# A change to a kernel

A Trainium2 kernel in raw Bass for eight cores. Each change is traced through the code before it is run; then its result is given, and at the end why.

## The inputs

From the reference program:

~~~python
D_MODEL = 1024
BATCH = 8
SEQ = 2048
DEPTH = 1
DEC_BATCH = 128
DEC_SEQ = 4
PAST_LEN = 16384
PAGE_SIZE = 128
MIX_WIDTH = D_MODEL
CONV_CH = MIX_WIDTH // 2
CONV_GROUPS = 8
MLP_CH = MIX_WIDTH - CONV_CH
MLP_HEADS = 8
MLP_HEAD_DIM = MLP_CH // MLP_HEADS
CONV_K = 3
CHUNK = 128
EPS = 1e-6
PROJ_WIDTH = 4 * CONV_CH + 3 * MLP_CH
kernel_name = "hybrid_shortconv_chunkmlp_adaln_step"
def setup_inputs(seed: int = 0) -> dict:
    key = jax.random.key(seed)
    ks = jax.random.split(key, 20)
    f = jnp.float32
    nrm = lambda k, shape: jax.random.normal(k, shape, f)
    inputs = {
        "x_prompt": nrm(ks[0], (BATCH, SEQ, D_MODEL)),
        "x_sample": nrm(ks[1], (DEC_BATCH, DEC_SEQ, D_MODEL)),
        "state_conv": nrm(ks[2], (DEPTH, DEC_BATCH, CONV_K - 1, CONV_CH)),
        "c_prompt": nrm(ks[3], (BATCH, D_MODEL)),
        "c_sample": nrm(ks[4], (DEC_BATCH, D_MODEL)),
        "w_ada": nrm(ks[5], (DEPTH, D_MODEL, 3 * D_MODEL)) * (0.5 * D_MODEL ** -0.5),
        "b_ada": nrm(ks[6], (DEPTH, 3 * D_MODEL)) * 0.02,
        "g_norm": 1.0 + 0.02 * nrm(ks[7], (DEPTH, D_MODEL)),
        "w_in": nrm(ks[8], (DEPTH, D_MODEL, PROJ_WIDTH)) * D_MODEL ** -0.5,
        "conv_w": nrm(ks[9], (DEPTH, CONV_K, CONV_CH)) * CONV_K ** -0.5,
        "g_v": 1.0 + 0.02 * nrm(ks[10], (DEPTH, MLP_CH)),
        "b_v": 0.02 * nrm(ks[11], (DEPTH, MLP_CH)),
        "w_s": nrm(ks[12], (DEPTH, MLP_HEADS, CHUNK, CHUNK)) * CHUNK ** -0.5,
        "b_s": 1.0 + 0.02 * nrm(ks[13], (DEPTH, MLP_HEADS, CHUNK)),
        "w_out": nrm(ks[14], (DEPTH, MIX_WIDTH, D_MODEL)) * MIX_WIDTH ** -0.5,
        "g_final": 1.0 + 0.02 * nrm(ks[15], (D_MODEL,)),
    }
    return inputs
~~~

## The kernel

This version passes the check below. Parts that the changes do not touch are left out, as marked.

~~~python
import numpy as np
import concourse.bass as bass
import concourse.mybir as mybir
from concourse.bass_utils import run_bass_kernel_spmd
F32 = mybir.dt.float32
BF16 = mybir.dt.bfloat16
ALU = mybir.AluOpType
AF = mybir.ActivationFunctionType
EPS = 1e-6
NCORES = 8
D = 1024
SEQ = 2048
NSAMP = 64
NPV = 44
NH = 4
NT = (4, 4, 3, 3, 2)
NB = len(NT)
SB = 2
T0 = (0, 4, 8, 11, 14)
NP = tuple(128 * n for n in NT)
N = tuple(NP[b] + (NSAMP if b == SB else 0) for b in range(NB))
NTS = tuple(NT[b] + (b == SB) for b in range(NB))
def is_smp(b, i):
    return b == SB and i == NT[b]
def rows_of(b, i):
    return NSAMP if is_smp(b, i) else 128
TILE = {}
# ... lines 28 to 30 left out
PT = {}
# ... lines 32 to 34 left out
XA_BUF = {(0, 0): (0, "p", 1), (0, 1): (1, "p", 1), (0, 2): (2, "p", 1), (0, 3): (3, "p", 1),
# ... lines 36 to 38 left out
XA_OLD = {(2, 2): (2, 0), (2, 3): (2, 1), (3, 0): (2, 2), (3, 1): (2, 3), (3, 2): (3, 0), (4, 0): (3, 1), (4, 1): (3, 2)}
XA_LAST = {0: (0, 5), 1: (1, 4)}
HT_COPY = {(0, 0): ("dve", 1), (0, 1): ("dve", 2), (0, 2): ("dve", 3), (0, 3): ("dve", 4),
           (1, 0): ("dve", 5), (1, 1): ("act", 1), (1, 2): ("dve", 6), (1, 3): ("act", 2)}
NE = 8
EVICT = [(b, m) for j in range(2) for b in range(2) for m in range(4 * j, 4 * j + 4)]
EVICT_AT = {key: (("act", "dve")[n % 2], n // 2 + 1) for n, key in enumerate(EVICT)}
CONV = [(0, 0), (0, 1), (1, 0), (0, 2), (1, 1), (1, 2), (0, 3), (1, 3)]
NAHEAD = 5
CONV_AT = {key: n + 1 for n, key in enumerate(CONV)}
HALO_AT = {key: n + 1 for n, key in enumerate([(b, j) for b, j in CONV if b == 1]
                                              + [(b, j) for b in range(2, NB) for j in range(4)])}
MOD = {}
# ... lines 52 to 57 left out
def bank_order():
    out = [("T", b, i) for b in range(2) for i in range(4)] + [("ada",)]
    out += [("P", b, m) for b, m in EVICT[:9]] + [("bs",)] + [("P", b, m) for b, m in EVICT[9:]]
    out += [("V", 0, i) for i in range(4)]
# ... lines 62 to 98 left out
BANKS = bank_order()
NRING = len(EVICT) + 1
N_EARLY = 9 + NRING
BANK_NO, BANK_USE, BANK_OLD = {}, {}, {}
_old = {}
for _n, _key in enumerate(BANKS):
    _i = _n % 8 if _n < 9 else 1 + (_n - 9) % 7 if _n < N_EARLY else (_n - N_EARLY + 1 + NRING % 7) % 8
    BANK_NO[_key] = _i
    BANK_USE[_key] = BANK_USE[_old[_i]] + 1 if _i in _old else 1
    BANK_OLD[_key] = _old.get(_i)
    _old[_i] = _key
NTMP = 9
TMPS = tmp_order()
TMP_AT = {key: n for n, key in enumerate(TMPS)}
def build_nc():
    nc = bass.Bass("TRN2", target_bir_lowering=False)
    def din(name, shape):
        return nc.dram_tensor(name, list(shape), F32, kind="ExternalInput").ap()
    def dout(name, shape):
        return nc.dram_tensor(name, list(shape), F32, kind="ExternalOutput").ap()
# ... lines 119 to 142 left out
    def sb(name, shape, dtype):
        size = 2 if dtype == BF16 else 4
        for s in shape[1:]:
            size *= s
        off = place["at"]
        place["at"] = off + (size + 63) // 64 * 64
        assert place["at"] <= nc.sbuf_top, name
        return nc.alloc_sbuf_tensor_at(name, list(shape), dtype, offset=off)
# ... lines 151 to 156 left out
    NXN = 4
# ... lines 158 to 171 left out
    Wblk = sb("Wblk", [64, 8, 16, 4], BF16)
    ident = sb("ident", [128, 128], BF16)
    c_sb = sb("c_sb", [128, 136], F32)
    silucT = sb("silucT", [128, 8, 17], BF16)
# ... lines 176 to 221 left out
    banks = [nc.alloc_psum_tensor(f"pb{i}", [128, 512], F32) for i in range(8)]
    def cw(j, t):
        return pv[:, 24 + 3 * j + t:25 + 3 * j + t]
    def gvT(j):
        return pv[:, 36 + j:37 + j]
    def bvT(j):
        return pv[:, 40 + j:41 + j]
    def wsl(m, k):
        return wh[:, k // 4, m, k % 4, :] if m < NH else win_bf[:, m - NH, k, :]
    def s4(ap):
        return ap.rearrange("p (s i) -> p s i", i=4)
    def st_x(b, i):
        n, p = 2 * TILE[(b, i)], rows_of(b, i)
        return stat[0:p, n:n + 1], stat[0:p, n + 1:n + 2]
    def st_c(b, i):
        n = 40 + 2 * TILE[(b, i)]
        r = slice(64, 128) if is_smp(b, i) else slice(0, 128)
        return stat[:, n:n + 1], stat[:, n + 1:n + 2], r
    def st_v(g, p):
        return (stat[0:p, 80 + 16 * g:88 + 16 * g].rearrange("p (t c) -> p t c", c=2),
                stat[0:p, 88 + 16 * g:92 + 16 * g], stat[0:p, 92 + 16 * g:96 + 16 * g])
    def st_end(i):
        return stat[:, 180 + 4 * i:184 + 4 * i]
    def x_rows(b, i):
        return x_s[0:64, :] if is_smp(b, i) else x_p[(T0[b] + i) * 128:(T0[b] + i + 1) * 128, :]
    S = {}
    def sems(*names):
        for n in names:
            S[n] = nc.alloc_semaphore(name=n)
    sems(*[f"full{i}" for i in range(8)])
    sems("adam", "mu_act", "mu_dve", "ev_act", "ev_dve", "sh", "shb", "csb")
    sems("siluc", "sq", "ht_act", "bsT", "mod_act", "t1", "c1", "sgA", "vn", "vz", "sgG", "csq", "n1")
    sems("xn", "ht_dve", "bsp", "lgx", "ssH", "bsc", "ada", "mod_dve", "halo", "s", "tap1", "tap0", "bc", "vst", "vag",
         "vrs", "vnm", "tU", "mb", "bias2", "smp", "gate", "cg", "cr", "c2", "c3", "ncs", "ncp", "eg", "er", "e3")
    sems("consts", "ident", "sel", "xe", "xp", "spH", "ones", "wt", "wblk", "yA", "vp", "vS1", "vS2", "yG", "cp", "n2", "e2", "ep")
    sems("l_c", "l_pv", "l_bs", "l_st", "l_wsb", "l_bg", "l_gf", "l_gv", "l_bv", "l_wt", "l_gh0", "l_gh1", "l_gs",
         "o_nvs", "o_ncs", "o_ncp", "o_e0", "o_e1")
    sems(*[f"l_xp{i}" for i in range(8)], "l_xq0", "l_xq1", "l_xs0", "l_xs1", *[f"l_xc{i}" for i in range(3)], *[f"o_y{i}" for i in range(3)],
         *[f"l_ht{i}" for i in range(4)], *[f"l_ada{i}" for i in range(8)], *[f"l_adb{i}" for i in range(8)], "l_adg0", "l_adg1", "l_wh0", "l_wh1",
         *[f"l_win{i}" for i in range(NH // 2, 12)], "l_wv0", "l_wv1", "l_wv2", "l_wv3", "l_wo0", "l_wo1")
    def at(b, j):
        return 4 * b + j + 1
    def cat(b, j):
        return CONV_AT[(b, j)] if b < 2 else 4 * b + j + 1
    def bank(key):
        n = BANK_NO[key]
        return banks[n], S[f"full{n}"], BANK_USE[key]
    def emptied(key):
        kind, rest = key[0], key[1:]
        if kind == "T":
            eng, n = HT_COPY[rest]
            return S["ht_" + eng], n
        if kind == "P":
            b, m = rest
            if (b, m) in EVICT_AT:
                eng, n = EVICT_AT[(b, m)]
                return S["ev_" + eng], n
            if m < 16:
                return S[("t1", "s", "bc", "sgA")[m % 4]], cat(b, m // 4)
            return S[("tU", "sgG")[m % 2]], at(b, (m - 16) // 2)
        if kind == "V":
            return (S["vz"], 1) if is_smp(*rest) else (S["vn"], PT[rest] + 1)
        if kind == "C":
            b, i, n = rest
            return (S["eg"], 2 * i + n + 1) if b == NB - 1 else (S["cg"], TILE[(b, i)] + 1)
        return {"bs": (S["bsT"], 1), "ada": (S["csb"], 1), "bias2": (S["bias2"], 1),
                "gate": (S["gate"], 1), "M": (S["mb"], at(*rest) if len(rest) > 1 else 0)}[kind]
    def tmp(key):
        return tmpb[TMP_AT[key] % NTMP]
    def tmp_free(key):
        n = TMP_AT[key] - NTMP
        if n < 0:
            return None
        kind, rest = TMPS[n][0], TMPS[n][1:]
        if kind == "px":
            return S["smp"], 2 * rest[0] + 2
        if kind == "vz":
            return S["vS1"], 1
        if kind in ("t1", "c1", "c2", "sgA"):
            return S[{"t1": "s", "c1": "bc", "c2": "yA", "sgA": "yA"}[kind]], cat(*rest)
        return S[{"sgG": "tU", "tU": "yG", "mb": "yG"}[kind]], at(*rest)
    def tensor_program(pe):
        taken = []
        def take(key):
            n = len(taken)
            assert BANKS[n] == key, (BANKS[n], key)
            taken.append(key)
            if BANK_OLD[key]:
                pe.wait_ge(*emptied(BANK_OLD[key]))
            return banks[BANK_NO[key]], S[f"full{BANK_NO[key]}"]
        def transposes(b, i):
            bk, full = take(("T", b, i))
            tv = bk.bitcast(BF16)[:].rearrange("p (k t) -> p k t", k=8)
            rn = xn[TILE[(b, i)] % NXN]
            pe.wait_ge(S["xn"], TILE[(b, i)] + 1)
            for k in range(8):
                ins = pe.transpose(out=tv[:, k, :], in_=rn[:, k * 128:(k + 1) * 128], identity=ident[:])
            ins.then_inc(full, 1)
        def scale_columns(bk, k):
            pe.wait_ge(S[f"l_ada{k}"], 16)
            if k > 0:
                pe.wait_ge(S["ada"], k)
            for kk in range(8):
                ins = pe.matmul(bk[:, 17 * k:17 * k + 17], lhsT=wada[k][:, kk, :], rhs=silucT[:, kk, :],
                                start=(kk == 0), stop=(kk == 7))
            ins.then_inc(S["adam"], 1)
        def shift_columns(bk, k):
            pe.wait_ge(S[f"l_adb{k}"], 16)
            if k == 0:
                pe.wait_ge(S["ada"], 8)
            col = 136 + 17 * k
            for kk in range(8):
                ins = pe.matmul(bk[:, col:col + 17], lhsT=wada[k][:, kk, :], rhs=silucT[:, kk, :],
                                start=(kk == 0), stop=(kk == 7))
            ins.then_inc(S["adam"], 1)
        def shift_products(bk, full, k):
            pe.wait_ge(S["shb"], k + 1)
            for m in range(NE):
                ins = pe.matmul(bk[:, 288 + 8 * m + k:289 + 8 * m + k], lhsT=wsl(m, k), rhs=shb[:, k:k + 1],
                                start=True, stop=True)
            if k == 7:
                ins.then_inc(full, 1)
        def slice_ready(b, k):
            eng, n = MOD[(b, k)]
            pe.wait_ge(S["mod_" + eng], n)
            if b == SB and k % 4 == 0:
                pe.wait_ge(S["smp"], 2 * (k // 4) + 2)
        def project(b, m):
            bk, full = take(("P", b, m))
            if b == 0 and m % 2 == 0:
                pe.wait_ge(S[f"l_win{m // 2}"], 16)
            early_tile = b < 2 and m < NE
            h = (hU if early_tile else hT)[b % 2]
            for k in range(8):
                if b > 0 and m == (0 if b > 1 else NE):
                    slice_ready(b, k)
                ins = pe.matmul(bk[:, 0:N[b]], lhsT=wsl(m, k), rhs=h[:, k, 0:N[b]], start=(k == 0), stop=(k == 7))
            ins.then_inc(full, 1)
        def project_slice(b, k):
            pe.wait_ge(S[("mu_dve", "mu_act")[b]], k + 1)
            for m in range(4 - b):
                bk, full = early[(b, m)]
                ins = pe.matmul(bk[:, 0:512], lhsT=wsl(m, k), rhs=hU[b][:, k, :], start=(k == 0), stop=(k == 7))
                if k == 7:
                    ins.then_inc(full, 1)
        def first_v_tiles():
            vt = [take(("V", 0, i)) for i in range(4)]
            for q in range(4):
                pe.wait_ge(S[f"l_wv{q}"], 16)
                for i in range(4):
                    for k in range(2 * q, 2 * q + 2):
                        if i == 0:
                            slice_ready(0, k)
                        ins = pe.matmul(vt[i][0][:, :], lhsT=hT[0][:, k, i * 128:(i + 1) * 128], rhs=wv_bf[:, k, :],
                                        start=(k == 0), stop=(k == 7))
                    if q == 3:
                        ins.then_inc(vt[i][1], 1)
                if q == 0:
                    shift_products(adb, adfull, 7)
        def v_tile(b, i):
            p = rows_of(b, i)
            bk, full = take(("V", b, i))
            for k in range(8):
                ins = pe.matmul(bk[0:p, :], lhsT=hT[b % 2][:, k, i * 128:i * 128 + p], rhs=wv_bf[:, k, :],
                                start=(k == 0), stop=(k == 7))
            ins.then_inc(full, 1)
        def mixing(b, j):
            bk, full = take(("M", b, j))
            for i in range(NTS[b]):
                if is_smp(b, i):
                    if j == 0:
                        pe.wait_ge(S["vz"], 2)
                        pe.wait_ge(S["wblk"], 3)
                elif j == 0:
                    pe.wait_ge(S["vn"], PT[(b, i)] + 1)
                for half in range(2):
                    h, p = 2 * j + half, slice(64 * half, 64 * half + 64)
                    if is_smp(b, i):
                        ins = pe.matmul(bk[p, NP[b]:N[b]], lhsT=vn_s[:, h * 64:(h + 1) * 64], rhs=Wblk[:, h, :, :],
                                        start=True, stop=True)
                    else:
                        ins = pe.matmul(bk[p, i * 128:(i + 1) * 128], lhsT=vn_bf[i][:, h * 64:(h + 1) * 64],
                                        rhs=Wt[:, h, :], start=True, stop=True)
            ins.then_inc(full, 1)
        def out_tile(b, i):
            r = slice(64, 128) if is_smp(b, i) else slice(0, 128)
            (b0, full0), (b1, full1) = take(("C", b, i, 0)), take(("C", b, i, 1))
            if (b, i) == (0, 0):
                pe.wait_ge(S["l_wo0"], 16)
                pe.wait_ge(S["l_wo1"], 16)
            if i == 0:
                pe.wait_ge(S["yA"], max(cat(b, jj) for jj in range(4)))
                pe.wait_ge(S["yG"], at(b, 2))
            for k in range(8):
                if i == 0 and k == 7:
                    pe.wait_ge(S["yG"], at(b, 3))
                lhsT = yT[b % 2][:, k, i * 128:i * 128 + rows_of(b, i)]
                ins0 = pe.matmul(b0[r, :], lhsT=lhsT, rhs=wout_bf[:, 0, k, :], start=(k == 0), stop=(k == 7))
                ins1 = pe.matmul(b1[r, :], lhsT=lhsT, rhs=wout_bf[:, 1, k, :], start=(k == 0), stop=(k == 7))
            ins0.then_inc(full0, 1)
            ins1.then_inc(full1, 1)
        def last_tiles():
            b = NB - 1
            acc = [take(("C", b, i, n)) for i in range(2) for n in range(2)]
            def step(q, k):
                i, n = q // 2, q % 2
                return pe.matmul(acc[q][0][:, :], lhsT=yT[b % 2][:, k, i * 128:(i + 1) * 128], rhs=wout_bf[:, n, k, :],
                                 start=(k == 0), stop=(k == 7))
            pe.wait_ge(S["yA"], at(b, 3))
            pe.wait_ge(S["yG"], at(b, 2))
            for q in range(2):
                for k in range(7):
                    step(q, k)
            pe.wait_ge(S["yG"], at(b, 3))
            for q in range(2):
                step(q, 7).then_inc(acc[q][1], 1)
            for q in range(2, 4):
                for k in range(8):
                    ins = step(q, k)
                ins.then_inc(acc[q][1], 1)
        pe.wait_ge(S["ident"], 2)
        for b in range(2):
            for i in range(4):
                transposes(b, i)
        pe.wait_ge(S["siluc"], 1)
        adb, adfull = take(("ada",))
        scale_columns(adb, 0)
        early = {}
        for b, m in EVICT[:7]:
            early[(b, m)] = take(("P", b, m))
        pe.wait_ge(S["l_wh0"], 16)
        for k in range(1, 7):
            scale_columns(adb, k)
            if k == 5:
                pe.wait_ge(S["l_wh1"], 16)
            project_slice(0, k - 1)
            project_slice(1, k - 1)
        project_slice(0, 6)
        scale_columns(adb, 7)
        project_slice(1, 6)
        project_slice(0, 7)
        project_slice(1, 7)
        project(1, 3)
        for k, (b, m) in enumerate(EVICT[8:16]):
            project(b, m)
            if k > 0:
                shift_products(adb, adfull, k - 1)
            shift_columns(adb, k)
            if k == 0:
                bk, full = take(("bs",))
                pe.wait_ge(S["sel"], 3)
                pe.wait_ge(S["bsp"], 5)
                for q in range(3):
                    ins = pe.matmul(bk[:, :], lhsT=sel, rhs=bs_p[q], start=(q == 0), stop=(q == 2))
                ins.then_inc(full, 1)
        first_v_tiles()
        for b in range(2):
            for m in range(8, 12):
                project(b, m)
        bk, full = take(("bias2",))
        pe.wait_ge(S["wt"], 1)
        pe.wait_ge(S["ones"], 1)
        for h in range(8):
            ins = pe.matmul(bk[64 * (h % 2):64 * (h % 2) + 64, (h // 2) * 128:(h // 2 + 1) * 128],
                            lhsT=ones_bf[:, 0:64], rhs=Wt[:, h, :], start=True, stop=True)
        ins.then_inc(full, 1)
        for b in range(2):
            for m in range(12, 16):
                project(b, m)
        for b in range(NB):
            last = b == NB - 1
            if b > 1:
                for j in range(4):
                    for m in range(4 * j, 4 * j + 4):
                        project(b, m)
                    if j == (1 if last else 2):
                        for i in range(NTS[b]):
                            v_tile(b, i)
            for j in range(4):
                project(b, 16 + 2 * j)
                project(b, 17 + 2 * j)
                mixing(b, j)
                if b == 0 and j == 2:
                    for i in range(4):
                        v_tile(1, i)
                if b > 0 and j < NTS[b - 1]:
                    out_tile(b - 1, j)
            if b == 0:
                pe.wait_ge(S["lgx"], 2)
                bk, full = take(("gate",))
                for n in range(2):
                    pe.wait_ge(S[f"l_adg{n}"], 16)
                for k in range(8):
                    for n in range(2):
                        ins = pe.matmul(bk[64 * n:64 * n + 64, :], lhsT=lgx[:, k, :], rhs=wadg[n][:, k, :],
                                        start=(k == 0), stop=(k == 7))
                ins.then_inc(full, 1)
        last_tiles()
    def scalar_program(act):
        squared = []
        def scratch_free(sem, v):
            if squared:
                act.wait_ge(*squared[-1])
            squared.append((S[sem], v))
        def square_x(b, i):
            p = rows_of(b, i)
            buf, queue, use = XA_BUF[(b, i)]
            act.wait_ge(S[f"l_x{queue}{buf}"], 16 * use)
            scratch_free("sq", TILE[(b, i)] + 1)
            act.activation(out=junk[0:p, :], in_=xa[buf][0:p, :], func=AF.Square,
                           accum_out=st_x(b, i)[0]).then_inc(S["sq"], 1)
        def ht_copy(b, i):
            bk, full, v = bank(("T", b, i))
            act.wait_ge(full, v)
            act.copy(out=hT[b % 2][:, :, i * 128:(i + 1) * 128],
                     in_=bk.bitcast(BF16)[:].rearrange("p (k t) -> p k t", k=8)).then_inc(S["ht_act"], 1)
        def modulate(b, k):
            h = hT[b % 2][:, k, 0:NP[b]]
            act.activation(out=h, in_=h, func=AF.Identity, scale=aT[:, k, 0:1],
                           bias=shT[:, k, 0:1]).then_inc(S["mod_act"], 1)
        def held(b, m):
            if (b, m) in EVICT_AT:
                eng, n = EVICT_AT[(b, m)]
                act.wait_ge(S["ev_" + eng], n)
                return kept[(b, m)]
            bk, full, v = bank(("P", b, m))
            act.wait_ge(full, v)
            return bk[:, 0:N[b]]
        def evict(b, m):
            bk, full, v = bank(("P", b, m))
            act.wait_ge(full, v)
            act.copy(out=kept[(b, m)], in_=bk[:, :]).then_inc(S["ev_act"], 1)
        def scale_only(k):
            act.wait_ge(S["ada"], k + 1)
            act.activation(out=hU[1][:, k, :], in_=hT[1][:, k, :], func=AF.Copy, scale=aT[:, k, 0:1]).then_inc(S["mu_act"], 1)
        def conv_h(b, j):
            h, t1 = held(b, 4 * j), tmp(("t1", b, j))[:, 0:N[b]]
            if tmp_free(("t1", b, j)):
                act.wait_ge(*tmp_free(("t1", b, j)))
            if b < 2 and 4 * j < NE:
                act.wait_ge(S["csb"], 1)
                act.activation(out=t1, in_=h, func=AF.Identity, bias=csb[:, 4 * j:4 * j + 1]).then_inc(S["t1"], 1)
            else:
                act.copy(out=t1, in_=h).then_inc(S["t1"], 1)
        def conv_c(b, j):
            c1 = tmp(("c1", b, j))
            if tmp_free(("c1", b, j)):
                act.wait_ge(*tmp_free(("c1", b, j)))
            act.wait_ge(S["s"], cat(b, j))
            ins = act.activation(out=c1[:, 0:NP[b]], in_=spad[j][:, 2:2 + NP[b]], func=AF.Copy, scale=cw(j, 2))
            if b == SB:
                ins = act.activation(out=s4(c1[:, NP[b]:N[b]]), in_=ssamp[j][:, :, 2:6], func=AF.Copy, scale=cw(j, 2))
            ins.then_inc(S["c1"], 1)
        def silu_a(b, j):
            m = 4 * j + 3
            z, sg = held(b, m), tmp(("sgA", b, j))[:, 0:N[b]]
            if tmp_free(("sgA", b, j)):
                act.wait_ge(*tmp_free(("sgA", b, j)))
            if b < 2 and m < NE:
                act.activation(out=sg, in_=z, func=AF.Silu, bias=csb[:, m:m + 1]).then_inc(S["sgA"], 1)
            else:
                act.activation(out=sg, in_=z, func=AF.Silu).then_inc(S["sgA"], 1)
        def silu_g(b, j):
            bk, full, v = bank(("P", b, 17 + 2 * j))
            act.wait_ge(full, v)
            if tmp_free(("sgG", b, j)):
                act.wait_ge(*tmp_free(("sgG", b, j)))
            act.activation(out=tmp(("sgG", b, j))[:, 0:N[b]], in_=bk[:, 0:N[b]], func=AF.Silu).then_inc(S["sgG"], 1)
        def scale_v(b, i):
            bk, full, v = bank(("V", b, i))
            g = b if b <= SB else b + 1
            _, rs, nm = st_v(g, 128)
            act.wait_ge(S["vnm"], g + 1)
            if i == 0 and b > 0:
                _, mfull, mv = bank(("M", b - 1, 3))
                act.wait_ge(mfull, mv)
            act.activation(out=vn_bf[i][:, :], in_=bk[:, :], func=AF.Identity, bias=nm[:, i:i + 1],
                           scale=rs[:, i:i + 1]).then_inc(S["vn"], 1)
        def scale_v_sample():
            bk, full, v = bank(("V", SB, NT[SB]))
            _, rs, nm = st_v(SB + 1, 64)
            vz = tmp(("vz",))
            act.wait_ge(S["vnm"], SB + 2)
            act.wait_ge(*tmp_free(("vz",)))
            act.activation(out=vz[0:64, :], in_=bk[0:64, :], func=AF.Identity, bias=nm[:, 0:1],
                           scale=rs[:, 0:1]).then_inc(S["vz"], 1)
            act.wait_ge(S["vz"], 1)
            act.copy(out=vn_s[:, :], in_=vz[0:64, :]).then_inc(S["vz"], 1)
        def square_c(b, i):
            ss, _, r = st_c(b, i)
            act.wait_ge(S["cr"], TILE[(b, i)] + 1)
            scratch_free("csq", TILE[(b, i)] + 1)
            act.activation(out=junk[r, :], in_=ob[TILE[(b, i)] % 3][r, :], func=AF.Square,
                           accum_out=ss[r, :]).then_inc(S["csq"], 1)
        def square_end(i, n0, n1):
            o = ob[TILE[(NB - 1, i)] % 3][:, n0:n1]
            act.wait_ge(S["er"], 1 if i == 0 else 2 + n0 // 512)
            scratch_free("csq", TILE[(NB - 1, 0)] + (1 if i == 0 else 2 + n0 // 512))
            act.activation(out=junk[:, n0:n1], in_=o, func=AF.Square, scale=D ** -0.5,
                           accum_out=st_end(i)[:, n0 // 512:n0 // 512 + 1]).then_inc(S["csq"], 1)
        def scale_old(b, i):
            _, rs, _ = st_c(b, i)
            o = ob[TILE[(b, i)] % 3]
            act.wait_ge(S["cp"], TILE[(b, i)] + 1)
            act.activation(out=o[:, :], in_=o[:, :], func=AF.Copy, scale=rs).then_inc(S["n1"], 1)
        act.wait_ge(S["l_c"], 16)
        act.activation(out=silucT[:].rearrange("p k j -> p (k j)"), in_=c_sb[:], func=AF.Silu).then_inc(S["siluc"], 1)
        for b in range(2):
            for i in range(4):
                square_x(b, i)
        ht_copy(1, 1)
        ht_copy(1, 3)
        act.wait_ge(S["ht_act"], 2)
        act.wait_ge(S["ht_dve"], 6)
        for k in range(8):
            scale_only(k)
        for n in range(0, 10, 2):
            evict(*EVICT[n])
        bk, full, v = bank(("bs",))
        act.wait_ge(full, v)
        act.copy(out=bsT[:].rearrange("p j t -> p (j t)"), in_=bk[:, :]).then_inc(S["bsT"], 1)
        for k in range(8):
            if k in (2, 4, 6):
                evict(*EVICT[8 + k])
            act.wait_ge(S["sh"], k + 1)
            modulate(1, k)
        act.wait_ge(S["l_pv"], 16)
        for n, (b, j) in enumerate(CONV):
# ... lines 650 to 702 left out
    def vector_program(dve):
# ... lines 704 to 716 left out
        def ht_copy(b, i):
            bk, full, v = bank(("T", b, i))
            dve.wait_ge(full, v)
            dve.tensor_copy(out=hT[b % 2][:, :, i * 128:(i + 1) * 128],
                            in_=bk.bitcast(BF16)[:].rearrange("p (k t) -> p k t", k=8)).then_inc(S["ht_dve"], 1)
        def held(b, m):
            if (b, m) in EVICT_AT:
                eng, n = EVICT_AT[(b, m)]
                dve.wait_ge(S["ev_" + eng], n)
                return kept[(b, m)]
            bk, full, v = bank(("P", b, m))
            dve.wait_ge(full, v)
            return bk
        def evict(b, m):
            bk, full, v = bank(("P", b, m))
            dve.wait_ge(full, v)
            dve.tensor_copy(out=kept[(b, m)], in_=bk[:, :]).then_inc(S["ev_dve"], 1)
        def scale_vectors(k):
            bk = bank(("ada",))[0]
            dve.wait_ge(S["adam"], k + 1)
            dve.tensor_scalar(out=aT[:, k, :], in0=bk[:, 17 * k:17 * k + 17], scalar1=bsc[:, k:k + 1],
                              scalar2=gT[:, k:k + 1], op0=ALU.add, op1=ALU.mult).then_inc(S["ada"], 1)
            dve.wait_ge(S["ada"], k + 1)
            dve.tensor_scalar(out=hU[0][:, k, :], in0=hT[0][:, k, :], scalar1=aT[:, k, 0:1], scalar2=None,
                              op0=ALU.mult).then_inc(S["mu_dve"], 1)
        def shift_vectors(k):
            bk = bank(("ada",))[0]
            dve.wait_ge(S["adam"], 9 + k)
            dve.tensor_scalar(out=shT[:, k, :], in0=bk[:, 136 + 17 * k:153 + 17 * k], scalar1=badaT[:, k:k + 1],
                              scalar2=None, op0=ALU.add).then_inc(S["sh"], 1)
            dve.tensor_scalar(out=shb[:, k:k + 1], in0=bk[:, 136 + 17 * k:137 + 17 * k], scalar1=badaT[:, k:k + 1],
                              scalar2=None, op0=ALU.add).then_inc(S["shb"], 1)
            dve.wait_ge(S["sh"], k + 1)
            modulate(0, k)
        def modulate(b, k):
            h = hT[b % 2][:, k, 0:NP[b]]
            dve.tensor_scalar(out=h, in0=h, scalar1=aT[:, k, 0:1], scalar2=shT[:, k, 0:1], op0=ALU.mult,
                              op1=ALU.add).then_inc(S["mod_dve"], 1)
        def modulate_sample(hf):
            ks = slice(4 * hf, 4 * hf + 4)
            tv = tmp(("px", hf))[:, 0:256].rearrange("p (k s i) -> p k s i", k=4, i=4)
            hv = hT[SB % 2][:, ks, NP[SB]:N[SB]].rearrange("p k (s i) -> p k s i", i=4)
            dve.wait_ge(*tmp_free(("px", hf)))
            dve.tensor_tensor(out=tv, in0=hv, in1=aT[:, ks, 1:17].unsqueeze(3).to_broadcast([128, 4, 16, 4]),
                              op=ALU.mult).then_inc(S["smp"], 1)
            dve.wait_ge(S["smp"], 2 * hf + 1)
            dve.tensor_tensor(out=hv, in0=tv, in1=shT[:, ks, 1:17].unsqueeze(3).to_broadcast([128, 4, 16, 4]),
                              op=ALU.add).then_inc(S["smp"], 1)
# ... lines 765 to 801 left out
        def conv_b(b, j):
            m = 4 * j + 2
            gate_b, c2, c1 = held(b, m)[:, 0:N[b]], tmp(("c2", b, j))[:, 0:N[b]], tmp(("c1", b, j))[:, 0:N[b]]
            dve.wait_ge(S["tap0"], cat(b, j))
            if b < 2 and m < NE:
                dve.scalar_tensor_tensor(out=c2, in0=gate_b, scalar=csb[:, m:m + 1], in1=c1, op0=ALU.add,
                                         op1=ALU.mult).then_inc(S["bc"], 1)
            else:
                dve.tensor_tensor(out=c2, in0=gate_b, in1=c1, op=ALU.mult).then_inc(S["bc"], 1)
        def y_a(b, j):
            dve.wait_ge(S["bc"], cat(b, j))
            dve.wait_ge(S["sgA"], cat(b, j))
            dve.tensor_tensor(out=yT[b % 2][:, j, 0:N[b]], in0=tmp(("c2", b, j))[:, 0:N[b]],
                              in1=tmp(("sgA", b, j))[:, 0:N[b]], op=ALU.mult).then_inc(S["yA"], 1)
# ... lines 816 to 829 left out
        def v_offsets(b, g, tiles):
            n = len(tiles)
            mv, rs, nm = st_v(g, rows_of(b, tiles[0]))
            dve.wait_ge(S["vp"], g + 1)
            dve.scalar_tensor_tensor(out=nm[:, 0:n], in0=mv[:, 0:n, 0], scalar=-1.0, in1=rs[:, 0:n], op0=ALU.mult,
                                     op1=ALU.mult).then_inc(S["vnm"], 1)
        def v_statistics(b, g, tiles):
            v_means(b, g, tiles)
            v_offsets(b, g, tiles)
        def gate_u(b, j):
            bk, full, v = bank(("P", b, 16 + 2 * j))
            dve.wait_ge(full, v)
            if tmp_free(("tU", b, j)):
                dve.wait_ge(*tmp_free(("tU", b, j)))
            dve.wait_ge(S["sgG"], at(b, j))
            dve.tensor_tensor(out=tmp(("tU", b, j))[:, 0:N[b]], in0=bk[:, 0:N[b]], in1=tmp(("sgG", b, j))[:, 0:N[b]],
                              op=ALU.mult).then_inc(S["tU"], 1)
# ... lines 847 to 882 left out
        def out_mean(b, i):
            ss, rs, _ = st_c(b, i)
            dve.wait_ge(S["csq"], TILE[(b, i)] + 1)
            dve.tensor_scalar(out=rs, in0=ss, scalar1=1.0 / D, scalar2=EPS, op0=ALU.mult,
                              op1=ALU.add).then_inc(S["c2"], 1)
        def out_norm(b, i):
            _, rs, r = st_c(b, i)
            o = ob[TILE[(b, i)] % 3]
            if (b, i) == (0, 0):
                dve.wait_ge(S["l_gf"], 16)
            dve.wait_ge(S["cp"], TILE[(b, i)] + 1)
            dve.scalar_tensor_tensor(out=o[r, :], in0=o[r, :], scalar=rs[r, :], in1=gf_bc[r, :], op0=ALU.mult,
                                     op1=ALU.mult).then_inc(S["c3"], 1)
        def gate_end(i, n):
            bk, full, v = bank(("C", NB - 1, i, n))
            q = TILE[(NB - 1, i)]
            sl = slice(512 * n, 512 * n + 512)
            dve.wait_ge(full, v)
            if n == 0:
                dve.wait_ge(S[f"o_y{q % 3}"], 16 * (q // 3))
            dve.tensor_tensor(out=ob[q % 3][:, sl], in0=bk[:, :], in1=gate_p[:, sl], op=ALU.mult).then_inc(S["eg"], 1)
        def add_end(i, n0, n1):
            o, sl = ob[TILE[(NB - 1, i)] % 3], slice(n0, n1)
            buf, use = XA_LAST[i]
            dve.wait_ge(S[f"l_xs{buf}"], 16 * use)
            dve.wait_ge(S["eg"], 2 * i + n1 // 512)
            dve.tensor_tensor(out=o[:, sl], in0=o[:, sl], in1=xa[buf][:, sl], op=ALU.add).then_inc(S["er"], 1)
        def norm_end(i, n0, n1):
            o, sl = ob[TILE[(NB - 1, i)] % 3], slice(n0, n1)
            dve.wait_ge(S["ep"], i + 1)
            dve.scalar_tensor_tensor(out=o[:, sl], in0=o[:, sl], scalar=st_end(i)[:, 3:4], in1=gf_bc[:, sl],
                                     op0=ALU.mult, op1=ALU.mult).then_inc(S["e3"], 1)
# ... lines 915 to 951 left out
        for k in range(8):
            if k % 2 == 1:
                evict(*EVICT[8 + k])
            shift_vectors(k)
        bk, full, v = bank(("ada",))
        dve.wait_ge(full, v)
        dve.tensor_reduce(out=csb[:], in_=bk[:, 288:288 + 8 * NE].rearrange("p (m k) -> p m k", k=8),
# ... lines 959 to 1061 left out
    def gpsimd_program(pool):
        def load_x(b, i):
            buf, queue, _ = XA_BUF[(b, i)]
            pool.dma_start(out=xa[buf][:, :], in_=x_rows(b, i)).then_inc(S[f"l_x{queue}{buf}"], 16)
        def load_scale(k):
            pool.dma_start(out=wada[k][:].rearrange("p k c -> p (k c)"), in_=wada_l[0, k]).then_inc(S[f"l_ada{k}"], 16)
        def load_shift(k):
            pool.wait_ge(S["adam"], k + 1)
            pool.dma_start(out=wada[k][:].rearrange("p k c -> p (k c)"), in_=wada_l[1, k]).then_inc(S[f"l_adb{k}"], 16)
        def load_win(i):
            pool.dma_start(out=win_bf[:, 2 * i - NH:2 * i + 2 - NH, :, :].rearrange("p m k c -> p (m k c)"),
                           in_=win_l[i - NH // 2]).then_inc(S[f"l_win{i}"], 16)
        def load_half(h):
            pool.dma_start(out=wh[:, h, :, :, :].rearrange("p m k c -> p (m k c)"), in_=winh_l[h]).then_inc(S[f"l_wh{h}"], 16)
        def root_x(b, i):
            ss, rs = st_x(b, i)
            n, p = TILE[(b, i)], rows_of(b, i)
            pool.wait_ge(S["sq"], n + 1)
            pool.tensor_scalar(out=rs, in0=ss, scalar1=1.0 / D, scalar2=EPS, op0=ALU.mult,
                               op1=ALU.add).then_inc(S["xe"], 1)
            pool.wait_ge(S["xe"], n + 1)
            pool.tensor_tensor(out=rs, in0=rs, in1=mhalf[0:p, 0:1], op=ALU.pow).then_inc(S["xp"], 1)
        def root_v(b, g):
            p, n = (64, 1) if g == SB + 1 else (128, NT[b])
            rs = st_v(g, p)[1][:, 0:n]
            pool.wait_ge(S["vrs"], g + 1)
            pool.tensor_tensor(out=rs, in0=rs, in1=mhalf[0:p, 0:n], op=ALU.pow).then_inc(S["vp"], 1)
        def root_c(b, i):
            _, rs, _ = st_c(b, i)
            pool.wait_ge(S["c2"], TILE[(b, i)] + 1)
            pool.tensor_tensor(out=rs, in0=rs, in1=mhalf[:, 0:1], op=ALU.pow).then_inc(S["cp"], 1)
        def y_a(b, j):
            if j == 0 and b > 1:
                _, full, v = bank(("C", b - 2, NTS[b - 2] - 1, 1))
                pool.wait_ge(full, v)
            pool.wait_ge(S["bc"], cat(b, j))
            pool.wait_ge(S["sgA"], cat(b, j))
            pool.tensor_tensor(out=yT[b % 2][:, j, 0:N[b]], in0=tmp(("c2", b, j))[:, 0:N[b]],
                               in1=tmp(("sgA", b, j))[:, 0:N[b]], op=ALU.mult).then_inc(S["yA"], 1)
        def y_g(b, j):
            pool.wait_ge(S["tU"], at(b, j))
            pool.wait_ge(S["mb"], at(b, j))
            pool.tensor_tensor(out=yT[b % 2][:, 4 + j, 0:N[b]], in0=tmp(("tU", b, j))[:, 0:N[b]],
                               in1=tmp(("mb", b, j))[:, 0:N[b]], op=ALU.mult).then_inc(S["yG"], 1)
        def norm_old(b, i):
            o = ob[TILE[(b, i)] % 3]
            pool.wait_ge(S["n1"], 1)
            for n in range(2):
                sl = slice(512 * n, 512 * n + 512)
                pool.tensor_tensor(out=o[:, sl], in0=o[:, sl], in1=gf_bc[:, sl], op=ALU.mult).then_inc(S["n2"], 1)
        def root_end(i):
            e = st_end(i)
            pool.wait_ge(S["csq"], TILE[(NB - 1, 0)] + 2 * i + 1)
            pool.tensor_scalar(out=e[:, 2:3], in0=e[:, 0:1], scalar1=e[:, 1:2] if i == 1 else EPS,
                               scalar2=EPS if i == 1 else 0.0, op0=ALU.add, op1=ALU.add).then_inc(S["e2"], 1)
            pool.wait_ge(S["e2"], i + 1)
            pool.tensor_tensor(out=e[:, 3:4], in0=e[:, 2:3], in1=mhalf[:, 0:1], op=ALU.pow).then_inc(S["ep"], 1)
# ... lines 1119 to 1123 left out
        pool.memset(st_c(SB, NT[SB])[0], 0.0).then_inc(S["consts"], 1)
        pool.memset(ident[:], 0.0).then_inc(S["ident"], 1)
        pool.wait_ge(S["ident"], 1)
        pool.affine_select(out=ident[:], in_=ident[:], compare_op=ALU.not_equal, fill=1.0, base=0,
                           pattern=[[-1, 128]], channel_multiplier=1).then_inc(S["ident"], 1)
        load_scale(0)
        load_scale(1)
# ... lines 1131 to 1237 left out
    def sync_program(sp):
        def load_x(b, i):
            buf = XA_BUF[(b, i)][0]
            sp.wait_ge(S["xn"], TILE[XA_OLD[(b, i)]] + 1)
            sp.dma_start(out=xa[buf][0:rows_of(b, i), :], in_=x_rows(b, i)).then_inc(S[f"l_xs{buf}"], 16)
        def transpose_x(b, i):
            p = rows_of(b, i)
            if i == 0:
                _, full, v = bank(("P", b - 2, 23))
                sp.wait_ge(full, v)
            sp.wait_ge(S["xn"], TILE[(b, i)] + 1)
            sp.dma_start(out=hT[b % 2][:, :, i * 128:i * 128 + p], in_=xn[TILE[(b, i)] % NXN][0:p, :],
                         transpose=True).then_inc(S[f"l_ht{i}"], 16)
        def load_residual(b, i):
            t = TILE[(b, i)]
            _, _, r = st_c(b, i)
            if t >= 3:
                sp.wait_ge(S["cr"], t - 2)
            sp.dma_start(out=xc[t % 3][r, :], in_=x_rows(b, i)).then_inc(S[f"l_xc{t % 3}"], 16)
        def store_y(b, i):
            t = TILE[(b, i)]
            _, _, r = st_c(b, i)
            dst = y_s[0:64, :] if is_smp(b, i) else y_p[(T0[b] + i) * 128:(T0[b] + i + 1) * 128, :]
            if b == NB - 1:
                sp.wait_ge(S["e3"], 1)
            elif (b, i) == (NB - 2, 2):
                sp.wait_ge(S["n2"], 2)
            else:
                sp.wait_ge(S["c3"], t + 1)
            sp.dma_start(out=dst, in_=ob[t % 3][r, :]).then_inc(S[f"o_y{t % 3}"], 16)
        def load_first(b, i):
            buf = XA_BUF[(b, i)][0]
            sp.dma_start(out=xa[buf][:, :], in_=x_rows(b, i)).then_inc(S[f"l_xp{buf}"], 16)
# ... lines 1271 to 1354 left out
        def _(eng):
            tensor_program(eng)
        @block.scalar
        def _(eng):
            scalar_program(eng)
        @block.vector
        def _(eng):
            vector_program(eng)
        @block.gpsimd
        def _(eng):
            gpsimd_program(eng)
        @block.sync
        def _(eng):
            sync_program(eng)
    return nc
_CACHE = {}
def kernel(x_prompt, x_sample, state_conv, c_prompt, c_sample, w_ada, b_ada, g_norm, w_in, conv_w,
# ... lines 1372 to 1387 left out
    shared = {
# ... lines 1389 to 1400 left out
        "wsB": f(np.tile(ws0.transpose(2, 0, 1).reshape(4, 32), (16, 1))),
# ... lines 1402 to 1426 left out
~~~

## The check

Each version is built for the chip and then run in the instruction-level simulator with its race detector on. The run must end, and the outputs must be finite and agree with the reference within bounds. A version can fail by a data race, a semaphore race, a deadlock, NaN or inf, wrong values, a read of memory that it has not written, or a refusal by the build. The simulator fills memory that was never written with NaN and refuses most reads of bytes that still belong to an earlier tile.

## Change 1, to the kernel above

~~~diff
--- before.py
+++ after.py
@@ -439,13 +439,22 @@
                 for k in range(8):
                     ins = step(q, k)
                 ins.then_inc(acc[q][1], 1)
+        def warm(bk, n):
+            for _ in range(n):
+                pe.matmul(bk[:, 384:512], lhsT=ident[:], rhs=ident[:], start=True, stop=True)
         pe.wait_ge(S["ident"], 2)
         for b in range(2):
             for i in range(4):
                 transposes(b, i)
+                if (b, i) == (0, 2):
+                    pe.wait_ge(*emptied(("T", 0, 0)))
+                if (b, i) >= (0, 2):
+                    warm(banks[BANK_NO[("ada",)]], 4)
         pe.wait_ge(S["siluc"], 1)
         adb, adfull = take(("ada",))
         scale_columns(adb, 0)
+        pe.wait_ge(*emptied(("T", 0, 1)))
+        warm(banks[BANK_NO[("P", 0, 0)]], 12)
         early = {}
         for b, m in EVICT[:7]:
             early[(b, m)] = take(("P", b, m))
~~~

### Trace

1. Hunk inventory. `warm(bk, n)` is new: n matmuls into columns 384:512 of a bank, both operands `ident`, no increment. After `transposes(0, 2)`, PE waits on `emptied(("T", 0, 0))`; from (0,2) on, four warm matmuls go to the bank of `("ada",)`. After `scale_columns(adb, 0)`, PE waits on `emptied(("T", 0, 1))` and sends twelve to the bank of `("P", 0, 0)`. No allocation and no semaphore is new.

2. Banks. The first entries of `bank_order` are printed. T(0,0..3) are n=0..3, banks 0..3; T(1,0..3) are banks 4..7; ada is n=8, so 8 % 8 = 0, old user T(0,0). `EVICT[0]` is (0,0), at n=9: 1 + 0 % 7 = 1, old user T(0,1). The warm targets are therefore banks 0 and 1, and the two new waits name their old users.

3. Operand legality. `ident` is [128,128] BF16 in SBUF, so lhsT and rhs give K=128, M=128, N=128. The output is 128 F32 columns, 512 bytes inside one 2 KiB bank. `pe.wait_ge(S["ident"], 2)` precedes everything and covers both the memset and the `affine_select`. Legal, and the source is written.

4. Does a warm write in bank 0 meet the reader of T(0,0)? `HT_COPY[(0, 0)]` is ("dve", 1), so the new wait is `ht_dve` >= 1. That increment hangs on the `tensor_copy` reading bank 0, so it fires when the read is done. The wait sits in the (0,2) trip, before its first warm; the six trips (0,2), (0,3), (1,0)..(1,3) send 24 matmuls after it. The transposes of those later trips write banks 3 to 7, and copies of T(0,1) onward read banks 1 to 7. Nothing else touches bank 0 until ada.

5. Does the warm data or its flag harm the ada bank? `scale_columns` uses columns 17k to 17k+16, up to 135; `shift_columns` 136 to 271; `shift_products` 288 to 351. Columns 384:512 are outside all of these, and csb reads 288 to 351. The Trainium skill's PSUM page states that a starting matmul clears written-bits of the entire bank, so an open group would be damaged. No group is open: the last bank-0 warm comes before `take(("ada",))`, and the first ada matmul has `start=(kk == 0)`. Every group there runs its eight steps together.

6. Bank 1: the twelve matmuls follow `ht_dve` >= 2, the copy of T(0,1). `HT_COPY[(0, 1)]` is ("dve", 2), so that reader has finished. While they run, DVE may do `scale_vectors(0)`, which reads bank 0, a different bank. P(0,0) is then taken and its first `project_slice` matmul at k=0 has start=True over columns 0:512, replacing the identity products. Its reader, `evict(0, 0)`, waits on `full1` at `BANK_USE` 2. Warm adds nothing to that count: the first increment is T(0,1), the second the k=7 matmul. PE matmuls start and complete in program order, per the Trainium skill's TensorE page, so the unsignalled warm writes finish before the later signalled ones.

7. Can the second wait hang? Formerly `take(("P", 0, 0))`, the first of the early takes, made the same wait at this point, with only the dictionary creation between. No new dependency arises.

8. Can the first wait hang? Previously PE waited for `ht_dve` >= 1 only after all eight transposes; now T(0,3) and batch 1 are held behind it. By then T(0,0), T(0,1) and T(0,2) have been issued, so the copy's own `full0` >= 1 arrives. The danger is DVE queueing work needing T(0,3) before `ht_copy(0, 0)`. With `NXN = 4`, assuming tiles numbered in order, `scale_x(1, 3)` reuses the buffer of tile (0,3) and needs its transpose. A cycle would need DVE to issue all eight `scale_x` before its first copy. The driver order and `scale_x` are left out; no printed line puts that tile ahead of the copy. Scaling tiles (0,0) to (0,3), or up to (1,2), first would be harmless. ACT's `square_x` calls wait on loads and scratch, not PE.

9. Later reads of `ident`: the bank-1 warm reads it after the last transpose. `sb` advances `place["at"]` and gives `ident` its own bytes, and no printed writer follows. The new reads do not collide on the printed lines.

10. Weighing: bank, flag and count questions all close. The riskiest new access is the bank-0 write at (0,2), closed by `pe.wait_ge(*emptied(("T", 0, 0)))`. The residual doubt is the unseen DVE order in step 8. The forecast is that the version passes, with deadlock the next likeliest.

Verdict before the run: it passes the check (chance of passing: 88 in 100).

### Result

The version passed the check. It also gave the right result on a Trainium2 chip.

## Why change 1 passed

A near version failed with a data race:

~~~text
PsumBankConflict: PSUM bank conflict (core 0): DVE READ(pb0) and the earlier PE WRITE(pb0) both use PSUM bank 0, partitions 0-31, and nothing orders them: the earlier instruction is PE instruction #108 and engine DVE is only synchronized with PE instructions through #96.
Prior Instruction I-266 :  PE Matmult out=[dt.float32@pb0_set+384:[[512, 128], [1, 128]]] in=[dt.bfloat16@ident_72_set:[[128, 128], [1, 128]], dt.bfloat16@ident_72_set:[[128, 128], [1, 128]]] start_tensor_calc=True stop_tensor_calc=True tile_size=(128, 128) tile_position=(0, 0) 
[cut]
~~~

From that version to this one:

~~~diff
--- before.py
+++ after.py
@@ -440,7 +440,7 @@
                     ins = step(q, k)
                 ins.then_inc(acc[q][1], 1)
-        def warm(n):
+        def warm(bk, n):
             for _ in range(n):
-                pe.matmul(banks[0][:, 384:512], lhsT=ident[:], rhs=ident[:], start=True, stop=True)
+                pe.matmul(bk[:, 384:512], lhsT=ident[:], rhs=ident[:], start=True, stop=True)
         pe.wait_ge(S["ident"], 2)
         for b in range(2):
@@ -450,9 +450,10 @@
                     pe.wait_ge(*emptied(("T", 0, 0)))
                 if (b, i) >= (0, 2):
-                    warm(4)
+                    warm(banks[BANK_NO[("ada",)]], 4)
         pe.wait_ge(S["siluc"], 1)
         adb, adfull = take(("ada",))
         scale_columns(adb, 0)
-        warm(12)
+        pe.wait_ge(*emptied(("T", 0, 1)))
+        warm(banks[BANK_NO[("P", 0, 0)]], 12)
         early = {}
         for b, m in EVICT[:7]:
~~~

The place most likely to break is the second warm burst. `scale_columns(adb, 0)` ends with an increment of `adam`. DVE waits `dve.wait_ge(S["adam"], k + 1)` and then reads bank 0 in `scale_vectors(0)`. From that moment PE may not write bank 0 without an order against this read.

The near version did so: `warm(12)` wrote `banks[0][:, 384:512]`. Its message fits the count. Eight tiles of eight transposes make 64, six trips of four warms make 24, and eight ada matmuls follow, so #96 is the matmul that raises `adam` and #108 is the twelfth warm. DVE is synchronized through #96, and nothing orders the later warms against its read of pb0. Disjoint columns do not help: the Trainium skill's PSUM page says a conflict goes by bank and quadrant.

Here the burst goes to bank 1, the bank of `("P", 0, 0)`, behind `pe.wait_ge(*emptied(("T", 0, 1)))`, that is `ht_dve` >= 2, after the copy that reads bank 1. The first burst keeps bank 0, closed by `ht_dve` >= 1 before it starts. The later `start=(k == 0)` matmul overwrites the identity products, and PE completes matmuls in program order. The message shows the conflict; the rule on banks is the skill page's.

The trace in hindsight. Step 6 decided it: it set `scale_vectors(0)` reading bank 0 against warms in bank 1 and named the wait on `ht_dve` >= 2. It did not say that bank 0 would race there, which the near run shows.

Step 5 has one false phrase, "Every group there runs its eight steps together": the `shift_products` groups in that bank are single matmuls with `start=True, stop=True`. The conclusion stands, since no group is open during a warm.

Step 8 rested on the left-out `scale_x` and DVE driver and assumed tile numbering; the pass settles that no deadlock follows. Step 9's search for writers of `ident` covered printed lines; the pass settles that too.

Step 10 named the bank-0 write at (0,2) as the riskiest new access. The near version had that write behind the same wait, and its race was in the second burst.

To carry over. When filler matmuls are added to a PSUM bank, check every engine that may be reading any column of that bank from the last signalled PE write to it on, and find the wait that orders each such read against the filler.
